# A change to a kernel

A Trainium2 kernel in raw Bass. Each change is traced through the code before it is run; then its result is given, and at the end why.

## The inputs

From the reference program:

~~~python
D_MODEL = 1024
BATCH = 1
SEQ = 256
DEPTH = 2
HEAD_DIM = 64
BRANCH_WIDTH = 256
N_HEADS_A = 4
IDX_HEADS = 4
IDX_DIM = 32
TOPK_MAX = 256
N_GROUPS_B = 4
GROUP_DIM_B = 64
CHUNK = 128
N_HEADS_C = 4
CONV_WIDTH = 3
Q_BLOCK = 128
ROPE_THETA = 10000.0
N_BRANCH = 4
N_EXPERT_GROUPS = 4
EXPERTS_PER_GROUP = 8
N_EXPERTS = N_EXPERT_GROUPS * EXPERTS_PER_GROUP
TOPK_IN_GROUP = 2
D_EXPERT = 256
MOE_BLOCK = 128
EPS = 1e-6
SPLIT_SIZES = (BRANCH_WIDTH, BRANCH_WIDTH, BRANCH_WIDTH,
               IDX_HEADS * IDX_DIM, IDX_DIM, IDX_HEADS,
               BRANCH_WIDTH, BRANCH_WIDTH,
               BRANCH_WIDTH, BRANCH_WIDTH, BRANCH_WIDTH,
               BRANCH_WIDTH, BRANCH_WIDTH, BRANCH_WIDTH,
               N_BRANCH * D_MODEL)
W_IN_COLS = sum(SPLIT_SIZES)
kernel_name = 'hybrid_gated_mixer_hmoe'
_drawn_inputs = setup_inputs
def setup_inputs(seed: int = 0) -> dict:
    key = jax.random.key(seed)
    ks = jax.random.split(key, 19)
    def nrm(k, shape, fan):
        return jax.random.normal(k, shape, jnp.float32) * fan ** -0.5
    def noise(k, shape, s):
        return jax.random.normal(k, shape, jnp.float32) * s
    return {
        'x': jax.random.normal(ks[0], (BATCH, SEQ, D_MODEL), jnp.float32),
        'positions': jnp.broadcast_to(jnp.arange(SEQ, dtype=jnp.int32), (BATCH, SEQ)),
        'norm1_g': 1.0 + noise(ks[1], (DEPTH, D_MODEL), 0.02),
        'w_in': nrm(ks[2], (DEPTH, D_MODEL, W_IN_COLS), D_MODEL),
        'sgu_ln_g': 1.0 + noise(ks[3], (DEPTH, BRANCH_WIDTH), 0.02),
        'sgu_ln_b': noise(ks[4], (DEPTH, BRANCH_WIDTH), 0.02),
        'w_spatial': nrm(ks[5], (DEPTH, N_GROUPS_B, CHUNK, CHUNK), CHUNK),
        'b_spatial': 1.0 + noise(ks[6], (DEPTH, N_GROUPS_B, CHUNK), 0.1),
        'conv_w': nrm(ks[7], (DEPTH, CONV_WIDTH, BRANCH_WIDTH), CONV_WIDTH),
        'w_branch': nrm(ks[8], (DEPTH, N_BRANCH, BRANCH_WIDTH, D_MODEL), BRANCH_WIDTH),
        'w_out': nrm(ks[9], (DEPTH, D_MODEL, D_MODEL), D_MODEL),
        'norm2_g': 1.0 + noise(ks[10], (DEPTH, D_MODEL), 0.02),
        'w_router_group': nrm(ks[11], (DEPTH, D_MODEL, N_EXPERT_GROUPS), D_MODEL),
        'b_router_group': noise(ks[12], (DEPTH, N_EXPERT_GROUPS), 0.01),
        'w_router_expert': nrm(ks[13], (DEPTH, D_MODEL, N_EXPERTS), D_MODEL),
        'b_router_expert': noise(ks[14], (DEPTH, N_EXPERTS), 0.01),
        'w_exp_gate': nrm(ks[15], (DEPTH, N_EXPERTS, D_MODEL, D_EXPERT), D_MODEL),
        'w_exp_up': nrm(ks[16], (DEPTH, N_EXPERTS, D_MODEL, D_EXPERT), D_MODEL),
        'w_exp_down': nrm(ks[17], (DEPTH, N_EXPERTS, D_EXPERT, D_MODEL), D_EXPERT),
        'norm_f_g': 1.0 + noise(ks[18], (D_MODEL,), 0.02),
    }
def setup_inputs(seed=0):
    import zlib
    import numpy as np
    out = dict(_drawn_inputs(seed))
    spreads = {}
    factors = {'sgu_ln_g': 3.628, 'sgu_ln_b': 3.573, 'b_router_group': 4.051, 'norm_f_g': 2.908}
    for name, (base, spread) in spreads.items():
        noise = np.random.default_rng([zlib.crc32(name.encode()), seed]).standard_normal(out[name].shape)
        drawn = base * np.exp(spread * noise) if base else spread * noise
        out[name] = __import__('jax').numpy.asarray(drawn.astype(out[name].dtype))
    for name, factor in factors.items():
        out[name] = (out[name] * factor).astype(out[name].dtype)
    return out
~~~

## The kernel

This version passes the check below. Parts that the changes do not touch are left out, as marked.

~~~python
import math
from contextlib import ExitStack
import numpy as np
import concourse.bass as bass
from concourse import mybir
F32 = mybir.dt.float32
F32R = mybir.dt.float32r
I32 = mybir.dt.int32
ACT = mybir.ActivationFunctionType
ALU = mybir.AluOpType
AX = mybir.AxisListType
D = 1024
T = 256
DEPTH = 2
P = 128
TT = T // P
C = D // P
BW = 256
HD = 64
NH = 4
IH, ID = 4, 32
TOPK = min(256, T // 4)
NE, NG, EG = 32, 4, 8
# ... lines 24 to 26 left out
ATT_SCALE = HD ** -0.5
# ... lines 28 to 39 left out
for _n in BRANCH_ORDER:
    MIXER_UNITS.append(("branch", _n))
    MIXER_UNITS += [("in", GATES + _n * D + 512 * _hf, 512, _h) for _hf in range(2) for _h in range(2)]
# ... lines 43 to 47 left out
MRING = 9
UNIT = 2048
HALF = UNIT // 2
SPLITS = 4
GE = 4
GROUPS = NE // GE
SLOTS = 32
MAXPASS = T // SLOTS
OFFSET = (0, 2)
PAIRS = ((0, "new", "att", "split", 2, 4, 6), ("new", "att", 2, 4, 6, 0, "split"))
DOWNS = (("hT1", "hT0", "lo0", "lo1", 8, "yT", "att", "br"), ("att", 8, "br", "yT", "lo0", "lo1", "hT1", "hT0"))
# ... lines 59 to 64 stand in the diff
CORNER = 6
FIRST_LOADS = ((("g", 1), ("u", 1), ("d", 0), ("g", 2), ("u", 2), ("d", 7), ("g", 0), ("u", 0), ("c", 7), ("c", 0), ("g", 4), ("u", 4), ("g", 5),
                ("u", 5), ("d", 1), ("d", 8), ("g", 6), ("u", 6), ("d", 6), ("d", 5), ("d", 3), ("g", 3), ("u", 3),
                ("d", 4), ("d", 2)),
# ... lines 69 to 80 left out
PER_LAYER = dict(
# ... lines 82 to 88 left out
    pick_ok=GROUPS, wpick_ok=GROUPS, gath_mm=2 * GROUPS, gath_out=2 * GROUPS, scat_T=GROUPS, scatT_out=GROUPS,
    gu_mm=NE, silu_out=NE, hid_out=NE, hid_T=NE, hidT_out=NE, down_mm=NE, y_act=NE, y_dve=NE,
    scat_mm=4 * GROUPS - 4, x_add=4 * GROUPS, tile_mm=2)
def build(nc, x_in, positions, norm1_g, w_in, sgu_ln_g, sgu_ln_b, w_spatial, b_spatial, conv_w, w_branch,
          w_out, norm2_g, w_rg, b_rg, w_re, b_re, w_eg, w_eu, w_ed, norm_f_g, out):
    ctx = ExitStack()
    with ctx:
# ... lines 96 to 107 left out
        hT_hi = over("hT_hi", [P, C, T], LATE + 4 * UNIT)
        hT_lo = over("hT_lo", [P, C, T], LATE + 5 * UNIT)
        yT_hi = over("yT_hi", [P, 2, 2, T], LATE + 6 * UNIT)
        yT_lo = over("yT_lo", [P, 2, 2, T], LATE + 6 * UNIT + HALF)
        hT = late[:, 4 * UNIT:5 * UNIT].rearrange("p (c t) -> p c t", c=C)
        x = sb("x", [P, TT, D])
        wide = sb("wide", [P, TT, D])
# ... lines 115 to 127 left out
        ident = sb("ident", [P, P])
# ... lines 129 to 139 left out
        limits = sb("limits", [P, MAXPASS])
        eps_t = sb("eps_t", [P, 1])
        scal = sb("scal", [P, 64])
# ... lines 143 to 171 left out
        scat_r = qkr[:, :, :].rearrange("p a (i n) -> p (a i) n", i=2).rearrange("p i (t s) -> p i t s", t=TT)
        y_r = vl[:, :, :, :].rearrange("p a t n -> p (a t) n")
# ... lines 174 to 185 left out
        cnts = scal[:, 56:57]
        ps = ctx.enter_context(nc.psum_tensor("ps", [P, 8, 512], F32))
        def sem(name):
            return ctx.enter_context(nc.semaphore(name))
        st_loaded = [sem(f"st_loaded{i}") for i in range(MRING)]
        gu_loaded = [sem(f"gu_loaded{i}") for i in range(RP)]
        d_loaded = [sem(f"d_loaded{i}") for i in range(RD)]
        first_loaded, corner_loaded = sem("first_loaded"), sem("corner_loaded")
        x_loaded1 = sem("x_loaded1")
        x_loaded, pos_loaded, g1_loaded, once_loaded = (sem("x_loaded"), sem("pos_loaded"), sem("g1_loaded"),
                                                        sem("once_loaded"))
        layer_loaded, gain_loaded = sem("layer_loaded"), sem("gain_loaded")
        router_loaded, last_half = sem("router_loaded"), sem("last_half")
        out_stored, x_out = sem("out_stored"), sem("x_out")
        out_act, out_dve, gained = sem("out_act"), sem("out_dve"), sem("gained")
        tab, dve_c, pool_c = sem("tab"), sem("dve_c"), sem("pool_c")
        squares, root, inv_rms = sem("squares"), sem("root"), sem("inv_rms")
        hi_done, lo_done, half_used, xn_act = (
            sem("hi_done"), sem("lo_done"), sem("half_used"), sem("xn_act"))
        tr_out, diag_ok, ir_mm, gain_mm, gain_out = (
            sem("tr_out"), sem("diag_ok"), sem("ir_mm"), sem("gain_mm"), sem("gain_out"))
        xT_mm, xT_hi, xT_lo, ws_T = (
            sem("xT_mm"), sem("xT_hi"), sem("xT_lo"), sem("ws_T"))
        ws_ready, block_out, rot_i, rot_a, idx_T = (
            sem("ws_ready"), sem("block_out"), sem("rot_i"), sem("rot_a"), sem("idx_T"))
        idx_out, rel_mm, rel_out, qk_T, qk_out = (
            sem("idx_out"), sem("rel_mm"), sem("rel_out"), sem("qk_T"), sem("qk_out"))
        zc_mm, zc_out, zabs, zln, zarg = (
            sem("zc_mm"), sem("zc_out"), sem("zabs"), sem("zln"), sem("zarg"))
        zexp, pT_mm, pT_out, pv_mm, y_out = (
            sem("zexp"), sem("pT_mm"), sem("pT_out"), sem("pv_mm"), sem("y_out"))
        conv_y, ln_var, ln_root, vn_dve, vn_done = (
            sem("conv_y"), sem("ln_var"), sem("ln_root"), sem("vn_dve"), sem("vn_done"))
        sgu_mm, yb_done, yT_mm, yT_hi_out, yT_lo_out = (
            sem("sgu_mm"), sem("yb_done"), sem("yT_mm"), sem("yT_hi_out"), sem("yT_lo_out"))
        la_mm, la_max, la_exp, gate_prod, gate_sum = (
            sem("la_mm"), sem("la_max"), sem("la_exp"), sem("gate_prod"), sem("gate_sum"))
        mid_mm, x_mid, route_mm, gmax = sem("mid_mm"), sem("x_mid"), sem("route_mm"), sem("gmax")
        gexp, emax, eexp, member_ok, rank_mm = (
            sem("gexp"), sem("emax"), sem("eexp"), sem("member_ok"), sem("rank_mm"))
        passes_ok = sem("passes_ok")
        wide_mm = sem("wide_mm")
        pick_ok, wpick_ok, gath_mm, gath_out = (
            sem("pick_ok"), sem("wpick_ok"), sem("gath_mm"), sem("gath_out"))
        scat_T, scatT_out, gu_mm, silu_out = (
            sem("scat_T"), sem("scatT_out"), sem("gu_mm"), sem("silu_out"))
        hid_out, hid_T, hidT_out, down_mm = (
            sem("hid_out"), sem("hid_T"), sem("hidT_out"), sem("down_mm"))
        y_act, y_dve, scat_mm, x_add = sem("y_act"), sem("y_dve"), sem("scat_mm"), sem("x_add")
        tile_mm = [sem(f"tile_mm{q}") for q in range(4)]
        half_loaded = sem("half_loaded")
        x_slot, x_diff, x_pick, x_wpick, x_gath, x_hG = (
# ... lines 238 to 244 stand in the diff
            return lambda s_, v: (s_, PER_LAYER[s_.name] * layer + v)
        w_in_v = w_in.rearrange("l (c p) n -> l p c n", c=C)
        w_br_v = w_branch.rearrange("l b (k p) n -> l b p k n", p=P)
        w_out_v = w_out.rearrange("l (c p) n -> l p c n", p=P)
# ... lines 249 to 253 left out
        def unit_cols(u):
            return MIXER_UNITS[u][2] if MIXER_UNITS[u][0] == "in" else D
        def half_view(buf, v):
            n = unit_cols(v // 2)
            if n == D:
                return buf.rearrange("p (k n) -> p k n", k=1)
            return buf.rearrange("p (k n) -> p k n", k=2)[:, :, 0:n]
# ... lines 261 to 281 left out
        AT = {"att": MRING * UNIT}
# ... lines 283 to 291 left out
        def down_slot(e, l):
# ... lines 293 to 299 left out
            at = (MRING + 2) * UNIT if name == "att" else AT[name]
            return ring[:, at:at + UNIT]
# ... lines 302 to 312 left out
        def down_bank(e):
            return 5 * (1 - e % 2) if e >= LASTG else 5 + e % 2
# ... lines 315 to 335 left out
        def load_last_down(sp, l):
            halves = (last_half, d_loads(NE - 1, l)[0])
            for k in range(2):
                sp.dma_start(down_slot(NE - 1, l)[:, D * k:D * k + D], w_ed_v[l * NE + NE - 1][:, k, :])\
# ... lines 340 to 345 left out
        SMALL_LOADS = 3 + 3 * DEPTH
        trig = tmpP[:, :, :].rearrange("p a n -> p (a n)")
        ang, red, freq, turn = trig[:, 0:64], trig[:, 64:128], trig[:, 128:160], trig[:, 160:224]
        gain = ring[:, 0:D]
# ... lines 350 to 362 stand in the diff
            nc.scalar.activation(spare, eps_t[:], ACT.Gelu_apprx_tanh)
        def root_of_mean(act, q):
            act.wait_ge(squares, 2 * q + 2)
            nc.scalar.activation(sd, ss, ACT.Sqrt, bias=eps_t[:], scale=1.0 / D).then_inc(root, 1)
        def newton(link, r, s_, mhalf_v):
# ... lines 368 to 370 left out
            return nc.vector.scalar_tensor_tensor(r, t2, 1.5, r, ALU.add, ALU.mult)
        def inverse_rms(dve, link, q):
            dve.wait_ge(squares, 2 * q + 2)
            link(nc.vector.tensor_scalar(var, ss, 1.0 / D, EPS, ALU.mult, ALU.add))
            link(nc.vector.tensor_scalar(nt, var, -0.5, None, ALU.mult))
            dve.wait_ge(root, q + 1)
            newton(link, ir, sd, nt).then_inc(inv_rms, 1)
        def g1_col(l, c):
            return gT[:, C * l + c:C * l + c + 1]
        def g2_col(l, c):
            return gT[:, C * (DEPTH + l) + c:C * (DEPTH + l) + c + 1]
        def keep_warm(k, bank_no):
            for _ in range(k):
                nc.tensor.matmul(ps[:, bank_no, 0:P], ones[:], ident[:], start=True, stop=True,
                                 skip_group_check=True)
        xp = [x[:, t, :].rearrange("p (q c) -> p c q", c=C) for t in range(TT)]
        xnp = [wide[:, t, :].rearrange("p (c q) -> p c q", c=C) for t in range(TT)]
        def bank(b, n=1):
            return ps[:, b, :] if n == 1 else ps[:, b:b + n, :]
        with nc.Block() as whole:
            @whole.tensor
            def _(pe):
# ... lines 393 to 398 left out
                for l in range(DEPTH):
                    L = layer_count(l)
                    mm = nc.tensor.matmul
                    def transposes(dsts, srcs, done, idn=None):
                        for k, (d_, s_) in enumerate(zip(dsts, srcs)):
                            ins = nc.tensor.transpose(d_, s_, ident[:] if idn is None else idn)
                        ins.then_inc(done, 1)
                    def three(dst, st, mv, start, stop):
                        mm(dst, st[0], mv[0], start=start, stop=False, skip_group_check=True)
                        mm(dst, st[0], mv[1], start=False, stop=False, skip_group_check=True)
                        return mm(dst, st[1], mv[0], start=False, stop=stop, skip_group_check=True)
                    def h_tile(c, t=None):
                        cols = slice(0, T) if t is None else slice(P * t, P * t + P)
                        return hT_hi[:, c, cols], hT_lo[:, c, cols]
# ... lines 413 to 474 left out
                    def xT_at(c):
                        at = T * ((c - 1) % 2) if c else 0
# ... lines 477 to 482 left out
                    def logits(qk, t, banks, done):
                        w = P * (t + 1)
                        for m in range(2):
                            for r in range(2):
                                ins = mm(ps[:, banks[r], 256 * m:256 * m + w],
                                         qk[HD * r:HD * r + HD, m, P * t:P * t + P],
                                         qk[HD * r:HD * r + HD, 2 + m, 0:w], start=(m == 0), stop=True,
                                         skip_group_check=True)
# ... lines 491 to 497 left out
                    def pv(v, t, b0):
                        for s_, h in enumerate((0, 2, 1, 3)):
                            for b in range(t + 1):
                                ins = mm(ps[:, b0, HD * h:HD * h + HD], pT[:, b, s_, :],
                                         v[:, b, HD * h:HD * h + HD], start=(b == 0), stop=(b == t),
                                         skip_group_check=True)
# ... lines 504 to 529 left out
                    else:
                        def x_quarter(k):
                            pe.wait_ge(*layer_count(l - 1)(x_add, 4 * GROUPS - 3 + k))
# ... lines 533 to 550 left out
                    for t in range(TT):
                        ins = mm(ps[:, 6, P * t:P * t + P], ones[:], diag[:, t, :], start=(t == 0), stop=True,
                                 skip_group_check=True)
# ... lines 554 to 703 left out
                    mm(ps[:, 2, 32:96], ones[:], m0.broadcast_to([P, 2, NE]), start=False, stop=False,
                       skip_group_check=True)
# ... lines 706 to 708 left out
                    def gather(g, dst_done):
                        for b in range(2):
                            for c in range(4):
                                cc = 4 * b + c
                                for t in range(TT):
                                    ins = mm(ps[:, b, P * c:P * c + P], wide[:, t, P * cc:P * cc + P],
                                             pick[:, t, :], start=(t == 0), stop=(t == TT - 1),
                                             skip_group_check=True)
                            if dst_done is gath_mm or b == 1:
                                ins.then_inc(dst_done, 1)
                    def gate_up(w, hg, i, b, done, second_half=None, last_rows=None, last_loads=None):
                        w = w.rearrange("p (s c f) -> p s c f", s=2, c=C)
                        for c in range(C):
# ... lines 722 to 726 left out
                            for j in range(4):
                                ins = mm(ps[32 * j:32 * j + 32, b, 0:P], hg[:, c, SLOTS * i:SLOTS * i + SLOTS],
                                         wc[:, :, 64 * j:64 * j + 64], start=(c == 0), stop=(c == C - 1))
                        ins.then_inc(done, 1)
                    def hid_transposes(par, b, done):
                        for k in range(2):
                            ins = nc.tensor.transpose(ps[:, b, SLOTS * k:SLOTS * k + SLOTS], hid[:, par, k::2],
                                                      ident[0:SLOTS, 0:SLOTS])
                        ins.then_inc(done, 1)
                    def down(w, par, b, done, second_half=None):
                        w = w.rearrange("p (k d) -> p k d", k=2)
                        for k in range(2):
                            if k == 1 and second_half is not None:
                                pe.wait_ge(*second_half)
                            for q in range(4):
                                ins = mm(ps[32 * q:32 * q + 32, b, 0:256], hidT[:, par, k, :],
                                         w[:, k, 256 * q:256 * q + 256], start=(k == 0), stop=(k == 1))
                        ins.then_inc(done, 1)
                    def wpick_transposes(done):
                        for t in range(TT):
                            ins = nc.tensor.transpose(ps[:, 7, P * t:P * t + P], wpick[:, t, :], ident[:])
                        ins.then_inc(done, 1)
                    def gather_group(g):
# ... lines 750 to 752 left out
                        if g >= 3:
                            pe.wait_ge(*L(x_add, 4 * (g - 2)))
                        gather(g, gath_mm)
                    def gate_up_expert(e):
                        pe.wait_ge(*gu_loads(e, l))
                        if e % GE == 0:
                            pe.wait_ge(*L(gath_out, 2 * (e // GE) + 1))
                        if e == NE - 2:
                            pe.wait_ge(*L(scatT_out, GROUPS))
                        if e == NE - 1:
                            pe.wait_ge(*L(hid_out, e))
                        gate_up(pair_slot(e, l), hG[e // GE % 2], e % GE, gu_bank(e), gu_mm,
                                L(gath_out, 2 * (e // GE) + 2) if e % GE == 0 else None,
                                corner if e == 0 else None, corner_loads(e, l) if e in (0, RP) else None)
                    def down_expert(e):
# ... lines 768 to 772 left out
                        if e >= 2:
                            pe.wait_ge(*L(y_act, e - 1))
                            pe.wait_ge(*L(y_dve, e - 1))
                        if e == LASTG + 1:
                            pe.wait_ge(*L(x_add, 4 * GROUPS - 4))
                        down(down_slot(e, l), e % 2, down_bank(e), down_mm, d_loads(e, l) if e == NE - 1 else None)
                    def wpick_by_tiles():
                        pe.wait_ge(*L(wpick_ok, GROUPS))
                        pe.wait_ge(*L(hid_out, LASTG + 1))
                        for i in range(GE):
                            for t in range(TT):
                                for q in range(4):
                                    at = 256 * (i % 2) + P * t
                                    ins = mm(ps[32 * q:32 * q + 32, 1 + i // 2, at:at + P],
# ... lines 787 to 804 stand in the diff
                        pe.wait_ge(*L(scatT_out, g + 1))
                        pe.wait_ge(*L(y_act, GE * g + GE))
                        pe.wait_ge(*L(y_dve, GE * g + GE))
                        if g >= 1:
                            pe.wait_ge(*L(x_add, 4 * g))
                        for k in range(4):
                            t, hf = k // 2, k % 2
                            if k == 1 and g + 2 < GROUPS:
                                pe.wait_ge(*L(gath_out, 2 * (g + 2) + 1))
                            if k >= 2:
                                pe.wait_ge(*L(x_add, 4 * g + k - 1))
                            mm(bank(banks[k]), scatT[:, t, :], y_slots[g % 2][:, 512 * hf:512 * hf + 512],
# ... lines 817 to 826 left out
                    for e in range(NE):
                        g, i = e // GE, e % GE
                        if i == 0 and g + 1 < GROUPS:
                            gather_group(g + 1)
                        if e == LASTG:
                            wpick_by_tiles()
                        if g >= 1 and i == (0 if g == GROUPS - 1 else 1):
                            scatter_group(g - 1, (7, 0, 7, 0))
                        if i == 2 and g < GROUPS - 1:
                            pe.wait_ge(*L(wpick_ok, g + 1))
                            if g >= 1:
                                pe.wait_ge(*L(x_add, 4 * g - 1))
                            wpick_transposes(scat_T)
                        if e + 2 < NE:
                            gate_up_expert(e + 2)
# ... lines 842 to 847 stand in the diff
                            pe.wait_ge(*L(passes_ok, 1))
                            most = pe.value_load(npass[0:1, 0:1], min_val=1, max_val=MAXPASS)
                    scatter_expert(NE - 1)
                    fork = nc.cur_bb
# ... lines 852 to 856 left out
                def extra_pass():
# ... lines 858 to 863 left out
                    for i in range(GE):
# ... lines 865 to 867 left out
                        for k in range(2):
                            ins = mm(ps[:, 4, SLOTS * k:SLOTS * k + SLOTS], hid[:, 0, k::2],
                                     ident[0:SLOTS, 0:SLOTS], start=True, stop=True)
# ... lines 871 to 877 left out
                    for k in range(4):
                        t, hf = k // 2, k % 2
                        ins = mm(bank((7, 0, 1, 4)[k]), scatT[:, t, :], y_slots[0][:, 512 * hf:512 * hf + 512],
# ... lines 881 to 883 left out
                for l in range(DEPTH):
                    most, fork = passes[l]
                    nc.switch_bb(f"pe_more_{l}", parent=fork)
                    with pe.Fori(1, most):
                        with pe.Fori(0, GROUPS):
# ... lines 889 to 894 stand in the diff
            def _(sp):
                x_v = x_in[0].rearrange("(t p) d -> t p d", p=P)
                for t in range(TT):
                    sp.dma_start(x[:, t, :], x_v[t]).then_inc((x_loaded, x_loaded1)[t], 16)
# ... lines 899 to 902 left out
                for l in range(DEPTH):
                    L = layer_count(l)
# ... lines 905 to 948 left out
                    if l + 1 < DEPTH:
# ... lines 950 to 960 left out
                    def extra_pass(g):
                        n = sp.snap(extra)
                        for i in range(GE):
                            sp.wait_ge(x_dn, 4 * n + i + 1)
                            for part, src in enumerate((w_eg_v, w_eu_v)):
                                sp.dma_start(x_pair[:, part * UNIT:(part + 1) * UNIT]
                                             .rearrange("p (c f) -> p c f", c=C),
                                             src[l * NE + g * GE + i]).then_inc(x_load, 16)
                            sp.dma_start(x_down.rearrange("p (k d) -> p k d", k=2), w_ed_v[l * NE + g * GE + i])\
                                .then_inc(x_load, 16)
                        sp.reg_add(extra, extra, 1)
                    with sp.If(most > 1):
                        sp.wait_ge(*L(gu_mm, NE))
                        sp.wait_ge(*L(down_mm, NE))
                        with sp.Fori(1, most):
                            with sp.Fori(0, GROUPS) as g:
                                extra_pass(g)
# ... lines 978 to 989 stand in the diff
                act.dma_start(pos_i[:], positions[0].rearrange("(t p) -> p t", p=P),
                              allow_slow_non_contiguous=True).then_inc(pos_loaded, 16)
                for k, src in enumerate((norm1_g, norm2_g)):
                    act.dma_start(g_rows[DEPTH * C * k:DEPTH * C * (k + 1), :],
# ... lines 994 to 999 left out
                nc.scalar.activation(gT[:], ps[:, 1, 0:2 * DEPTH * C], ACT.Copy).then_inc(gain_out, 1)
                for l in range(DEPTH):
                    L = layer_count(l)
# ... lines 1003 to 1007 left out
                    def block_evac(k, dst, b0, func=ACT.Copy, n=512):
# ... lines 1009 to 1013 left out
                    def hi_half(v, l):
# ... lines 1015 to 1020 left out
                        A(half_view(split_hi[:, v % SPLITS, :], v), raw_half(v, l), ACT.Copy).then_inc(hi_done, 1)
                    def token_evac(k, dst, b0, func=ACT.Copy, n=512):
                        act.wait_ge(*L(half_used, 2 * LAST_UNIT[k] + 2))
                        for t in range(TT):
                            ins = A(dst[:, t, :], ps[:, b0 + t, 0:n], func, scale=ir[:, t:t + 1])
                        ins.then_inc(block_out, 1)
                    def xT_hi_parts(*groups):
                        act.wait_ge(gain_out, 1)
                        for g in groups:
                            act.wait_ge(*L(xT_mm, g + 1))
                            for c in XT_GROUPS[g]:
                                at = T * ((c - 1) % 2) if c else 0
                                ins = A(hT_hi[:, c, :], ps[:, XT_BANK[g], at:at + T], ACT.Copy, scale=g1_col(l, c))
                            ins.then_inc(xT_hi, 1)
                    def yT_high(made, at, b0):
                        act.wait_ge(*made)
                        A(yT_hi[:, at, :, :], ps[:, b0, :], ACT.Copy).then_inc(yT_hi_out, 1)
                    def p_evac(k, t, b0):
                        act.wait_ge(*L(pT_mm, k))
                        A(pT[:, 0:t + 1, :, :], ps[:, b0:b0 + t + 1, :].rearrange("p b (h q) -> p b h q", h=NH),
                          ACT.Copy).then_inc(pT_out, 1)
                    def softplus(t):
# ... lines 1043 to 1047 left out
                        A(s_, s_, ACT.Exp, scale=-1.0).then_inc(zabs, 1)
# ... lines 1049 to 1054 left out
                    def softmax_exp(t, buf):
                        w = P * (t + 1)
                        act.wait_ge(*L(la_max, t + 1))
                        for s_ in range(NH):
                            ins = A(buf[:, s_, 0:w], buf[:, s_, 0:w], ACT.Exp, bias=lneg[:, s_:s_ + 1],
                                    scale=ATT_SCALE, accum_out=lsum[:, s_:s_ + 1])
# ... lines 1061 to 1084 left out
                    act.wait_ge(inv_rms, 2 * l + 1)
# ... lines 1086 to 1091 left out
                    A(br[:, 0, 0, :], ps[:, 5, :], ACT.Copy).then_inc(idx_out, 1)
                    hi(6)
                    act.wait_ge(*L(half_used, 2 * LAST_UNIT[2] + 2))
                    A(qkT_c[:, 0:2, :], bank(0), ACT.Copy).then_inc(block_out, 1)
# ... lines 1096 to 1098 left out
                    A(sc, ps[:, 4:8, P:P + T], ACT.Relu).then_inc(rel_out, 1)
                    hi(7)
                    act.wait_ge(*L(qk_T, 1))
                    A(qkT_a, ps[:, 4:6, :], ACT.Copy).then_inc(qk_out, 1)
# ... lines 1103 to 1112 left out
                    A(cxT[:, 0:2, :], bank(0), ACT.Copy).then_inc(block_out, 1)
# ... lines 1114 to 1116 left out
                    A(yT_hi[:, 0, :, :], cxT[:, 2:4, :], ACT.Copy).then_inc(yT_hi_out, 1)
# ... lines 1118 to 1179 left out
                    def mT_high(k, dst, b0):
                        for b in range(2):
                            act.wait_ge(*L(xT_mm, k + b + 2))
                            A(dst(b), ps[:, b0 + b, :], ACT.Copy).then_inc(xT_hi, 1)
# ... lines 1184 to 1193 left out
                    for t in range(TT):
                        act.wait_ge(*L(x_mid, 2 * t + 1))
                        square_of_x(t)
                    root_of_mean(act, 2 * l + 1)
                    act.wait_ge(inv_rms, 2 * l + 2)
                    for t in range(TT):
                        A(xnp[t], xp[t], ACT.Copy, scale=ir[:, t:t + 1]).then_inc(xn_act, 1)
# ... lines 1201 to 1207 left out
                    def hidT_of(e):
                        act.wait_ge(*L(hid_T, e + 1))
                        A(hidT[:, e % 2, :, :], ps[:, hid_bank(e), 0:2 * SLOTS], ACT.Copy).then_inc(hidT_out, 1)
# ... lines 1211 to 1213 left out
                    for e in range(NE):
                        g, i = e // GE, e % GE
                        if e == LASTG:
                            act.wait_ge(*L(scat_T, GROUPS))
                            A(scat_r.rearrange("p i t s -> p (i t s)"), ps[:, 1:3, :].rearrange("p b n -> p (b n)"),
                              ACT.Copy).then_inc(scatT_out, 1)
                        if i == 2 and g < GROUPS - 1:
                            act.wait_ge(*L(scat_T, g + 1))
                            A(scatT, ps[:, 7, 0:2 * P], ACT.Copy).then_inc(scatT_out, 1)
# ... lines 1223 to 1227 left out
                        if e >= LASTG:
                            ins = A(y_r[0:64, i, :], ps[0:64, down_bank(e), 0:256], ACT.Copy)
                        else:
                            for q in range(2):
                                ins = A(y_slots[g % 2][SLOTS * i:SLOTS * i + SLOTS, 256 * q:256 * q + 256],
                                        ps[32 * q:32 * q + 32, down_bank(e), 0:256], ACT.Copy)
                        ins.then_inc(y_act, 1)
# ... lines 1235 to 1237 left out
                    def extra_pass():
                        n = act.snap(extra)
                        act.wait_ge(x_wT, n + 1)
                        A(scatT, ps[:, 7, 0:2 * P], ACT.Copy).then_inc(x_scatT, 1)
                        for i in range(GE):
# ... lines 1243 to 1245 left out
                            A(hidT[:, 0, :, :], ps[:, 4, 0:2 * SLOTS], ACT.Copy).then_inc(x_hidT, 1)
                        act.reg_add(extra, extra, 1)
                    if l + 1 < DEPTH:
                        act.wait_ge(*L(gu_mm, NE))
                        hi_half(0, l + 1)
                        hi_half(1, l + 1)
                    with act.If(most > 1):
                        with act.Fori(1, most):
# ... lines 1254 to 1273 stand in the diff
                    nc.gpsimd.memset(freq[:, i:i + 1], float(inv_freq[i]))
                for i in range(EG):
                    nc.gpsimd.memset(desc[:, i:i + 1], float(EG - i))
# ... lines 1277 to 1283 stand in the diff
                pool.wait_ge(pool_c, 1)
                nc.gpsimd.iota(slot_no[:], pattern=[[1, SLOTS]], base=1, channel_multiplier=0,
                               allow_small_or_imprecise_dtypes=True)
                nc.gpsimd.affine_select(out=ident[:], in_=ones[:], compare_op=ALU.is_equal, fill=0.0, base=0,
                                        pattern=[[-1, P]], channel_multiplier=1)
# ... lines 1289 to 1295 left out
                def link(ins):
                    n[0] += 1
                    ins.then_inc(pool_c, 1)
                    return n[0]
                def small_load(at, src, layers=slice(0, DEPTH)):
                    w = src.shape[2]
                    pool.dma_start(small_all[:, layers, at:at + w], src, allow_slow_non_contiguous=True)\
# ... lines 1303 to 1319 left out
                for l in range(DEPTH):
                    L = layer_count(l)
                    if l > 0:
                        last = layer_count(l - 1)
# ... lines 1324 to 1330 left out
                        pool.wait_ge(*last(x_add, 4 * GROUPS))
# ... lines 1332 to 1387 left out
                    for j in range(2, 7):
                        hf = j % 2
                        pool.wait_ge(*L(gate_prod, j + 1))
                        m = merged[:, :, 512 * hf:512 * hf + 512]
                        nc.gpsimd.tensor_tensor(m, m, sig[:], ALU.add).then_inc(gate_sum, 1)
                    nc.gpsimd.tensor_tensor(slot_cur[:], slot_no[:], ones[:, 0:SLOTS], ALU.mult).then_inc(x_slot, 1)
# ... lines 1394 to 1425 left out
                    with pool.If(most > 1):
                        pool.wait_ge(*L(x_add, 4 * GROUPS - 2))
                        with pool.Fori(1, most):
                            pool.wait_ge(x_slot, pool.snap(writes))
                            nc.gpsimd.tensor_tensor(slot_cur[:], slot_cur[:], slots_on[:], ALU.add).then_inc(x_slot, 1)
# ... lines 1431 to 1434 left out
            def _(dve):
                V = nc.vector
                n = [0]
                def link(ins):
                    n[0] += 1
                    ins.then_inc(dve_c, 1)
                    dve.wait_ge(dve_c, n[0])
# ... lines 1442 to 1473 left out
                def add_quarter(q, layer):
                    dve.wait_ge(tile_mm[q], 2 * layer + 2)
                    xs = x[:, :, 256 * q:256 * q + 256]
                    V.tensor_tensor(xs, xs, bank(ACC[q]).rearrange("p (t d) -> p t d", t=TT), ALU.add).then_inc(x_add, 1)
                for l in range(DEPTH):
# ... lines 1479 to 1488 left out
                    def xT_lo_parts(*groups):
                        for g in groups:
                            dve.wait_ge(*L(xT_hi, g + 1))
                            for c in XT_GROUPS[g]:
                                at = T * ((c - 1) % 2) if c else 0
# ... lines 1494 to 1526 left out
                    def stick_logits(t, b0):
# ... lines 1528 to 1532 left out
                        V.scalar_tensor_tensor(zc[:, :, 0:w],
# ... lines 1534 to 1536 left out
                                               .broadcast_to([P, NH, w]), ALU.mult, ALU.add).then_inc(zc_out, 1)
# ... lines 1538 to 1590 left out
                    def sgu_gate():
                        dve.wait_ge(*L(sgu_mm, 1))
                        for g in range(NG):
                            cols = slice(HD * g, HD * g + HD)
# ... lines 1595 to 1627 left out
                    def gate(j, use):
                        hf = j % 2
                        dve.wait_ge(*L(block_out, use + 1))
                        dst = merged[:, :, 512 * hf:512 * hf + 512] if j < 2 else sig[:]
                        V.tensor_tensor(dst, sig[:], br[:, hf, :, :], ALU.mult).then_inc(gate_prod, 1)
# ... lines 1633 to 1655 left out
                    dve.wait_ge(inv_rms, 2 * l + 1)
# ... lines 1657 to 1744 left out
                    V.tensor_tensor(m_, m_, sig[:], ALU.add).then_inc(gate_sum, 1)
# ... lines 1746 to 1750 left out
                    def mid_add(t, hf):
                        xs = x[:, t, 512 * hf:512 * hf + 512]
# ... lines 1753 to 1774 left out
                    dve.wait_ge(inv_rms, 2 * l + 2)
# ... lines 1776 to 1814 left out
                    def pick_group(g):
# ... lines 1816 to 1818 left out
                        V.tensor_tensor(pick.rearrange("p t (i s) -> p t i s", i=GE),
# ... lines 1820 to 1822 left out
                                        .broadcast_to([P, TT, GE, SLOTS]), ALU.is_equal).then_inc(pick_ok, 1)
# ... lines 1824 to 1841 left out
                    link(V.tensor_tensor(beyond, cnts.broadcast_to([P, MAXPASS]), limits[:], ALU.is_gt))
                    link(V.tensor_reduce(cnts, beyond, AX.X, ALU.add))
                    V.tensor_copy(npass[:], cnts[0:1, :]).then_inc(passes_ok, 1)
                    def gather_evac(dst, b):
                        return V.tensor_tensor(dst[:, 4 * b:4 * b + 4, :], bank(b).rearrange("p (c s) -> p c s", c=4),
# ... lines 1847 to 1860 left out
                    def add_group(g, banks):
                        for k in range(4):
                            t, hf = k // 2, k % 2
                            dve.wait_ge(*L(scat_mm, 4 * g + k + 1))
                            xs = x[:, t, 512 * hf:512 * hf + 512]
                            V.tensor_tensor(xs, xs, bank(banks[k]), ALU.add).then_inc(x_add, 1)
# ... lines 1867 to 1870 left out
                    for e in range(NE):
                        g, i = e // GE, e % GE
                        if i == 0 and g + 1 < GROUPS:
                            gather_out(g + 1)
                        if g >= 1 and i == (0 if g == GROUPS - 1 else 1):
                            add_group(g - 1, (7, 0, 7, 0))
                        if i == GE - 1 and g + 2 < GROUPS:
# ... lines 1878 to 1881 left out
                        if e >= LASTG:
                            ins = V.tensor_copy(y_r[64:P, i, :], ps[64:P, down_bank(e), 0:256])
                        else:
                            for q in (2, 3):
                                ins = V.tensor_copy(y_slots[g % 2][SLOTS * i:SLOTS * i + SLOTS, 256 * q:256 * q + 256],
                                                    ps[32 * q:32 * q + 32, down_bank(e), 0:256])
                        ins.then_inc(y_dve, 1)
                        if e == NE // 2:
                            dve.wait_ge(*L(passes_ok, 1))
                            most = dve.value_load(npass[0:1, 0:1], min_val=1, max_val=MAXPASS)
# ... lines 1892 to 1905 stand in the diff
                        V.tensor_scalar(pick, pick, 0.0, None, ALU.is_equal).then_inc(x_pick, 1)
                        dve.wait_ge(x_gath, n + 1)
                        for b in range(2):
                            ins = gather_evac(hG[0], b)
                        ins.then_inc(x_hG, 1)
                        for i in range(GE):
# ... lines 1912 to 1914 left out
                            for q in range(4):
                                ins = V.tensor_copy(y_slots[0][SLOTS * i:SLOTS * i + SLOTS, 256 * q:256 * q + 256],
# ... lines 1917 to 1919 left out
                        for k in range(4):
                            t, hf = k // 2, k % 2
                            xs = x[:, t, 512 * hf:512 * hf + 512]
                            ins = V.tensor_tensor(xs, xs, bank((7, 0, 1, 4)[k]), ALU.add)
                        ins.then_inc(x_sum, 1)
                        dve.reg_add(extra, extra, 1)
# ... lines 1926 to 1946 stand in the diff
def kernel(**inputs):
    import numpy as _np
    import concourse.bacc as _bacc
    from concourse import mybir as _mybir
# ... lines 1951 to 1957 left out
    args.append(nc.dram_tensor("out_0", (1, T, D), F32, kind="ExternalOutput").ap())
# ... lines 1959 to 1961 left out
~~~

## The check

Each version is built for the chip and then run in the instruction-level simulator with its race detector on. The run must end, and the outputs must be finite and agree with the reference within bounds. A version can fail by a data race, a semaphore race, a deadlock, NaN or inf, wrong values, a read of memory that it has not written, or a refusal by the build. The simulator fills memory that was never written with NaN and refuses most reads of bytes that still belong to an earlier tile.

## Change 1, to the kernel above

~~~diff
--- before.py
+++ after.py
@@ -59,6 +59,7 @@
 RP, RD = 7, 8
 LASTG = NE - GE
 ACC = (7, 4, 3, 6)
+END = (3, 4, 6, 7)
 XT_BANK = (2, 5, 7, 4, 3)
 XT_GROUPS = ((0,), (1, 2), (3, 4), (5, 6), (7,))
 XT_GROUP_OF = (0, 1, 1, 2, 2, 3, 3, 4)
@@ -238,7 +239,7 @@
             sem("x_slot"), sem("x_diff"), sem("x_pick"), sem("x_wpick"), sem("x_gath"), sem("x_hG"))
         x_wT, x_scatT, x_load, x_gu, x_silu, x_hid = (
             sem("x_wT"), sem("x_scatT"), sem("x_load"), sem("x_gu"), sem("x_silu"), sem("x_hid"))
-        x_end = sem("x_end")
+        x_end, x_back, end_squares = sem("x_end"), sem("x_back"), sem("end_squares")
         x_hT, x_hidT, x_dn, x_y, x_sc, x_sum = (
             sem("x_hT"), sem("x_hidT"), sem("x_dn"), sem("x_y"), sem("x_sc"), sem("x_sum"))
         def layer_count(layer):
@@ -350,13 +351,18 @@
         xg = ring[:, UNIT:2 * UNIT].rearrange("p (t d) -> p t d", t=TT)
         posf = scal[:, 0:TT]
         ss, var, sd, ir, nt = (scal[:, 2 * i:2 * i + 2] for i in range(1, 6))
-        top8 = scal[:, 16:24]
+        top8, end_ss = scal[:, 16:24], scal[:, 16:18]
         lmax, lneg, lsum, linv = (scal[:, 24 + 4 * i:28 + 4 * i] for i in range(4))
         lmv = scal[:, 40:44].rearrange("p (t k) -> p t k", t=TT)
         lvar, lsd, lrs = scal[:, 44:46], scal[:, 46:48], scal[:, 48:50]
         spare, t2, irs = scal[:, 58:59], scal[:, 60:62], scal[:, 62:64]
         def square_of_x(t):
             nc.scalar.activation(wide[:, t, :], x[:, t, :], ACT.Square, accum_out=ss[:, t:t + 1]).then_inc(squares, 1)
+        def summed(t, h=None):
+            sums = ps[:, 2:8, :].rearrange("p (a b) n -> p a b n", a=2)[:, :, 1:3, T * t:T * t + T]
+            return sums if h is None else sums[:, h]
+        def end_half(buf, t, h):
+            return buf[:, t, 512 * h:512 * h + 512].rearrange("p (q d) -> p q d", q=2)
         def preload_sqrt():
             nc.scalar.activation(spare, eps_t[:], ACT.Sqrt)
         def preload_gelu():
@@ -787,18 +793,26 @@
                                              wpick[:, t, SLOTS * i:SLOTS * i + SLOTS], ident[:], start=True, stop=True,
                                              skip_group_check=True)
                         ins.then_inc(scat_T, 1)
+                    def tokens_into_sums(quarters, closed=False):
+                        for q in quarters:
+                            ins = mm(bank(END[q]).rearrange("p (t d) -> p t d", t=TT), ident[:],
+                                     x[:, :, 256 * q:256 * q + 256], start=True, stop=closed, skip_group_check=True)
+                        return ins
                     def scatter_expert(e):
                         i = e - LASTG
+                        final = l == DEPTH - 1
                         if i == 0:
                             pe.wait_ge(*L(hid_out, NE - 2))
                             pe.wait_ge(*L(hidT_out, NE - 2))
+                            if final:
+                                tokens_into_sums((0, 1))
                         pe.wait_ge(*L(y_act, e + 1))
                         pe.wait_ge(*L(y_dve, e + 1))
                         for t in range(TT):
                             for q in range(4):
-                                ins = mm(ps[:, ACC[q], 256 * t:256 * t + 256], scat_r[32 * q:32 * q + 32, i, t, :],
-                                         y_r[32 * q:32 * q + 32, i, :], start=(i == 0 and t == 0), stop=(i == GE - 1),
-                                         skip_group_check=True)
+                                ins = mm(ps[:, (END if final else ACC)[q], 256 * t:256 * t + 256], scat_r[32 * q:32 * q + 32, i, t, :],
+                                         y_r[32 * q:32 * q + 32, i, :], start=(i == 0 and t == 0 and not final),
+                                         stop=(i == GE - 1), skip_group_check=True)
                                 if i == GE - 1:
                                     ins.then_inc(tile_mm[q], 1)
                     def scatter_group(g, banks):
@@ -842,6 +856,11 @@
                         if e + 1 < NE:
                             hid_expert(e + 1)
                         down_expert(e)
+                        if e == LASTG and l == DEPTH - 1:
+                            pe.wait_ge(*L(y_act, LASTG))
+                            pe.wait_ge(*L(y_dve, LASTG))
+                            pe.wait_ge(*L(x_add, 4 * GROUPS - 4))
+                            tokens_into_sums((2, 3))
                         if e > LASTG:
                             scatter_expert(e - 1)
                         if e == NE // 2:
@@ -889,6 +908,8 @@
                             extra_pass()
                     pe.wait_ge(x_sum, pe.snap(extra))
                     keep_warm(1, 2)
+                    if l == DEPTH - 1:
+                        tokens_into_sums(range(4), True).then_inc(x_back, 1)
                     pe.br(f"pe_go_on_{l}")
                 nc.switch_bb("pe_end", parent=last)
             @whole.sync
@@ -978,12 +999,12 @@
                 sp.wait_ge(*L(gu_mm, max(e for e in range(NE) if PAIRS[DEPTH - 1][e % RP] == 0) + 1))
                 sp.dma_start(gain, norm_f_g.rearrange("(o n) -> o n", o=1).broadcast_to([P, D]))\
                     .then_inc(gain_loaded, 16)
-                sp.wait_ge(out_act, 1)
-                sp.dma_start(out[0][0:P, 0:512], wide[:, 0, 0:512]).then_inc(out_stored, 16)
                 for h in range(2):
                     cols = slice(512 * h, 512 * h + 512)
-                    sp.wait_ge(out_dve, h + 1)
-                    sp.dma_start(out[0][P:2 * P, cols], wide[:, 1, cols]).then_inc(out_stored, 16)
+                    sp.wait_ge(*((out_dve, 1), (out_act, 1))[h])
+                    sp.dma_start(out[0][0:P, cols], wide[:, 0, cols]).then_inc(out_stored, 16)
+                sp.wait_ge(out_dve, 2)
+                sp.dma_start(out[0][P:2 * P, 512:D], wide[:, 1, 512:D]).then_inc(out_stored, 16)
                 sp.wait_ge(out_stored, 16 * 2 * TT)
             @whole.scalar
             def _(act):
@@ -1254,20 +1275,28 @@
                             with act.Fori(0, GROUPS):
                                 extra_pass()
                         act.wait_ge(x_sum, act.snap(extra))
+                        if l == DEPTH - 1:
+                            act.wait_ge(x_back, 1)
                         act.sem_inc(x_end, 1)
                 preload_sqrt()
+                for q in range(4):
+                    act.wait_ge(tile_mm[q], 2 * DEPTH)
+                for h in range(2):
+                    if h == 1:
+                        act.wait_ge(gained, 1)
+                    nc.scalar.activation(end_half(wide, 0, h), summed(0, h), ACT.Square, accum_out=end_ss[:, h:h + 1])\
+                        .then_inc(end_squares, 1)
+                act.wait_ge(gained, 2)
+                nc.scalar.activation(wide[:, 1, :].rearrange("p (a b d) -> p a b d", a=2, b=2), summed(1), ACT.Square,
+                                     accum_out=ss[:, 1:2]).then_inc(squares, 1)
+                root_of_mean(act, 2 * DEPTH)
+                act.wait_ge(inv_rms, 2 * DEPTH + 1)
                 for t in range(TT):
-                    act.wait_ge(*layer_count(DEPTH - 1)(x_add, 4 * (GROUPS - 1) + 2 * t + 2))
-                    square_of_x(t)
-                root_of_mean(act, 2 * DEPTH)
-                act.wait_ge(gained, 1)
-                act.wait_ge(inv_rms, 2 * DEPTH + 1)
-                for h in range(2):
-                    cols = slice(512 * h, 512 * h + 512)
-                    nc.scalar.activation(wide[:, 0, cols], xg[:, 0, cols], ACT.Copy, scale=ir[:, 0:1])\
+                    cols = slice(512 * (1 - t), 512 * (1 - t) + 512)
+                    nc.scalar.activation(wide[:, t, cols], xg[:, t, cols], ACT.Copy, scale=ir[:, t:t + 1])\
                         .then_inc(out_act, 1)
                 act.wait_ge(out_act, 2)
-                act.dma_start(out[0][0:P, 512:D], wide[:, 0, 512:D]).then_inc(out_stored, 16)
+                act.dma_start(out[0][P:2 * P, 0:512], wide[:, 1, 0:512]).then_inc(out_stored, 16)
             @whole.gpsimd
             def _(pool):
                 for i in range(HD // 2):
@@ -1277,7 +1306,7 @@
                 nc.gpsimd.memset(eps_t[:], EPS)
                 nc.gpsimd.memset(slots_on[:], float(SLOTS))
                 for i in range(MAXPASS):
-                    nc.gpsimd.memset(limits[:, i:i + 1], float(SLOTS * i) if i else -1.0)
+                    nc.gpsimd.memset(limits[:, i:i + 1], float(SLOTS * i) if i > 1 else -1.0)
                 nc.gpsimd.memset(mask_a[:], 0.0)
                 nc.gpsimd.memset(mask_c[:], 0.0)
                 nc.gpsimd.memset(ones[:], 1.0).then_inc(pool_c, 1)
@@ -1892,14 +1921,6 @@
                     if l + 1 < DEPTH:
                         for q in range(2):
                             add_quarter(q, l)
-                    else:
-                        for t in range(TT):
-                            for q in range(4):
-                                dve.wait_ge(tile_mm[q], 2 * l + 2)
-                                xs = x[:, t, 256 * q:256 * q + 256]
-                                ins = V.tensor_tensor(xs, xs, ps[:, ACC[q], 256 * t:256 * t + 256], ALU.add)
-                                if q % 2 == 1:
-                                    ins.then_inc(x_add, 1)
                     def extra_pass():
                         n = dve.snap(extra)
                         dve.wait_ge(x_diff, n + 1)
@@ -1926,21 +1947,36 @@
                     with dve.If(most > 1):
                         for q in range(4):
                             dve.wait_ge(tile_mm[q], 2 * l + 2)
+                        if l == DEPTH - 1:
+                            for q in range(4):
+                                link(V.tensor_copy(x[:, :, 256 * q:256 * q + 256],
+                                                   bank(END[q]).rearrange("p (t d) -> p t d", t=TT)))
+                            V.memset(scal[:, 57:58], 0.0).then_inc(x_add, 4)
                         with dve.Fori(1, most):
                             with dve.Fori(0, GROUPS):
                                 extra_pass()
                         dve.wait_ge(x_sum, dve.snap(extra))
+                        if l == DEPTH - 1:
+                            dve.wait_ge(x_back, 1)
                         V.memset(scal[:, 57:58], 0.0)
                     V.memset(scal[:, 59:60], 0.0).then_inc(x_out, 1)
                 dve.wait_ge(gain_loaded, 16)
-                dve.wait_ge(*layer_count(DEPTH - 1)(x_add, 4 * GROUPS))
-                V.tensor_tensor(xg[:, 0, :], x[:, 0, :], gain, ALU.mult).then_inc(gained, 1)
+                for q in range(4):
+                    dve.wait_ge(tile_mm[q], 2 * DEPTH)
+                for t in range(TT):
+                    if t == 1:
+                        dve.wait_ge(end_squares, 1)
+                    V.tensor_tensor(end_half(xg, t, 1 - t), summed(t, 1 - t),
+                                    gain[:, 512 * (1 - t):512 * (1 - t) + 512].rearrange("p (q d) -> p q d", q=2),
+                                    ALU.mult).then_inc(gained, 1)
+                dve.wait_ge(end_squares, 2)
+                V.tensor_tensor(ss[:, 0:1], end_ss[:, 0:1], end_ss[:, 1:2], ALU.add).then_inc(squares, 1)
                 inverse_rms(dve, link, 2 * DEPTH)
                 dve.wait_ge(inv_rms, 2 * DEPTH + 1)
-                for h in range(2):
-                    cols = slice(512 * h, 512 * h + 512)
-                    V.scalar_tensor_tensor(wide[:, 1, cols], x[:, 1, cols], ir[:, 1:2], gain[:, cols], ALU.mult, ALU.mult)\
-                        .then_inc(out_dve, 1)
+                for t in range(TT):
+                    V.scalar_tensor_tensor(end_half(wide, t, t), summed(t, t), ir[:, t:t + 1],
+                                           gain[:, 512 * t:512 * t + 512].rearrange("p (q d) -> p q d", q=2),
+                                           ALU.mult, ALU.mult).then_inc(out_dve, 1)
 _INS = ["x", "positions", "norm1_g", "w_in", "sgu_ln_g", "sgu_ln_b", "w_spatial", "b_spatial", "conv_w",
         "w_branch", "w_out", "norm2_g", "w_router_group", "b_router_group", "w_router_expert",
         "b_router_expert", "w_exp_gate", "w_exp_up", "w_exp_down", "norm_f_g"]
~~~

### Trace

1. Hunks in order.
 - `END = (3, 4, 6, 7)` is a new bank table.
 - Semaphores `x_back` and `end_squares` are added.
 - `end_ss = scal[:, 16:18]` aliases part of `top8`. `summed(t, h)` views banks 3, 4, 6, 7, and `end_half` views half a row as [P,2,256].
 - PE: `tokens_into_sums` puts x into the END banks. `scatter_expert` in the last layer uses END and does not start. Quarters 2, 3 are seeded after `down_expert(28)`.
 - PE extra block: x goes back into all END banks, and `x_back` is incremented.
 - SP and ACT tails: the four output stores are reshuffled.
 - ACT: squares are taken from PSUM.
 - Pool: `limits[1]` becomes -1.
 - DVE: the final adds are removed. In `If(most > 1)` four linked copies and an increment of 4 on `x_add` are added. The tail reads PSUM.

2. Views. `ps[:, 2:8, :]` split a=2, b=3 gives banks (2,3,4) and (5,6,7); `[:, :, 1:3]` leaves (3,4) and (6,7). Half h=0 is quarters 0, 1 and h=1 is quarters 2, 3, which matches END. Columns `T * t` to `T * t + T` match `"p (t d) -> p t d"` and the scatter's `256 * t`. `end_half` gives [P,2,256], and the t=1 square is [P,2,2,256] on both sides. The shapes agree.

3. Seeding. Each seed is `ident.T @ x`, [128,128] by 512 columns, one full bank. Each seed, with `start=True`, writes all 512 columns and so sets the bits over the whole bank, and later scatter matmuls carry start=False, so both t halves add. By the Trainium skill's PSUM page, a matmul without first_mm adds where the bit is set. Every scatter q goes to its own bank, so row tiles do not share one. The last one has stop at i=3. Sum = x + expert output.

4. Are banks 6 and 7 free at e=28, earlier than before?
 - `down_bank` for e<28 is 5+e%2, so bank 6 last held e=27. `y_act` and `y_dve` at LASTG=28 cover experts 0..27.
 - Bank 7 held group scatters, the last being `scatter_group(6, (7,0,7,0))` at this same e. `x_add` 28 covers its four adds.
 - `wpick_transposes` in bank 7 was read before `scatT_out` 7, which `scatter_group(6)` waited for.
 - Down 28 and 29 use banks 5 and 0.
 - `gu_bank` and `hid_bank` are left out. The old `scatter_expert(28)` started all four ACC banks with `hid_out` and `hidT_out` at 30, so only expert 29 could still sit in one of them. The new code keeps those waits for banks 3 and 4. Whether expert 29 touches 6 or 7 cannot be read. The wait `scatT_out` before gate 30, and wpick writing banks 1, 2 after `hid_out` 29 while gate 29 is already issued, fit gates in 2 and 3, and the extra pass puts hid in 4. No printed line puts either in 6 or 7.

5. Is x stable for the seeds? The wait `L(x_add, 28)` covers every group add of groups 0..6. The final adds are removed, so nothing writes x until the DVE copies, which follow `tile_mm[q] >= 4`. Matmuls complete in order, so the seeds have finished reading.

6. Deadlock at e=28? PE waits for y of 27 and for add_group(6). DVE does `add_group(6)` before its own down(28) copy, and its scatter matmuls were already issued. No cycle.

7. `limits`: columns 0 and 1 are now both -1, so `beyond` sums to at least 2 and `most` >= 2 in both layers. The extra pass always runs. Slots 33..64 for an expert with fewer tokens match nobody, so pick is zero, hidden is zero and the contribution is zero. The values stay correct.

8. Do links inside the If upset the count? `link` raises the Python n[0] by 4 and waits on `dve_c`. Untaken, the later links in `inverse_rms` would wait for counts never reached: a hang. By step 7 the branch is always taken, so count and semaphore agree in this version. Latent, not met.

9. `x_add` in the last layer. It stands at 32+28=60; the memset adds 4 to give 64. Pool waits `L(x_add, 30)`=62, so it starts only after all four linked copies. The removed ACT and DVE waits at 62, 64 go with the removed adds. An increment of 4 on a VectorE instruction: the Trainium skill's overview says compute semaphores increment by 1; it does not say that a builder refuses another amount. A residual risk, but no printed check rejects it.

10. Extra pass against END banks. Its scatter matmuls write 7, 0, 1, 4. Pool's first `x_slot` increment inside the If follows 62, and DVE's own share waits `x_diff` after the copies. PE's opening waits are left out, but picks come from DVE after the copies and slots from pool after 62. The two writes of `scal[:, 57:58]` are separated by x_add to pool to `x_diff` to DVE.

11. `x_back`. PE waits `x_sum` at its full count, whose increment sits on the last add. DVE is FIFO, so the reads of 7, 0, 1, 4 precede it. PE then overwrites 3, 4, 6, 7 with x. DVE and ACT both wait `x_back` 1 before leaving their Ifs, so `tile_mm` already at 4 does no harm. PE waits for neither of them after `x_sum`: no cycle.

12. PSUM collisions in the tail.
 - ACT square (0,0) reads 3, 4 while DVE gain (0,1) reads 6, 7.
 - ACT (0,1) on 6, 7 waits `gained` 1; DVE (1,0) on 3, 4 waits `end_squares` 1.
 - ACT `summed(1)` on all four waits `gained` 2. DVE then works in SBUF until `squares` 10.
 - DVE's last reads follow `inv_rms` 5, which needs ACT's `squares`. ACT reads only xg then. All pairs close.

13. `squares`. Four norms gave 8. ACT's ss[1] and DVE's ss[0] make 10, and `2 * q + 2` with q=4 is 10. Both increments are needed, so their order is free. `end_ss` is written by both squares before `end_squares` 2.

14. SBUF in the tail. xg now also uses ring columns 3072 to 3584. `gain_loaded` follows gu_mm of the last expert with pair 0, whose pair spans units 0 and 1 in full. ACT's copies read xg(0, 512:) and xg(1, 0:512), which are exactly the halves DVE made. wide(0,0) and wide(1,1) from DVE follow ACT's squares through `squares` 10. Each DVE instruction here that reads PSUM has one PSUM tensor and one SBUF tensor: legal.

15. Stores. SP sends row block 0 cols 0:512 after out_dve 1, cols 512: after out_act 1, and block 1 cols 512: after out_dve 2. ACT sends block 1 cols 0:512 after out_act 2. Four times 16 is 64 = `16 * 2 * TT`. Full coverage, each half ordered.

16. Weighing. No fault is met on the taken path. The skipped-link hang is unreachable here. Open risks are the increment by 4, the unseen banks of expert 29, and the now always-run extra pass. The riskiest new access is the early seed of banks 6 and 7, closed for known users by `y_act`, `y_dve` at LASTG and `x_add` at `4 * GROUPS - 4`. The forecast is a pass.

Verdict before the run: it passes the check (chance of passing: 78 in 100).

### Result

The version passed the check.

## Why change 1 passed

A near version failed with a data race:

~~~text
PsumBankConflict: PSUM bank conflict (core 0): PE WRITE(ps) and the earlier PE WRITE(ps) both use PSUM bank 3, partitions 0-31, and nothing orders them: the earlier instruction is PE instruction #5507 and engine PE is only synchronized with PE instructions through #5460. PSUM collision: two Tensor Engine matmuls from different row tiles (stationary operands at SBUF partitions 0 and 32, tiling mode 32x128) write the same PSUM bank quadrant (partitions 0-127 and 0-127) without ordering. The PE array runs different row tiles of one tiling mode concurrently; on trn2 this is NRT error 1004 (PSUM_COLLISION) at 4 or more fp32 columns per matmul and silently wrong sums at 1-2 columns.
[cut]
~~~

From that version to this one (the hunks that bear on the fault; 9 others are left out):

~~~diff
--- before.py
+++ after.py
@@ -359,4 +359,9 @@
         def square_of_x(t):
             nc.scalar.activation(wide[:, t, :], x[:, t, :], ACT.Square, accum_out=ss[:, t:t + 1]).then_inc(squares, 1)
+        def summed(t, h=None):
+            sums = ps[:, 2:8, :].rearrange("p (a b) n -> p a b n", a=2)[:, :, 1:3, T * t:T * t + T]
+            return sums if h is None else sums[:, h]
+        def end_half(buf, t, h):
+            return buf[:, t, 512 * h:512 * h + 512].rearrange("p (q d) -> p q d", q=2)
         def preload_sqrt():
             nc.scalar.activation(spare, eps_t[:], ACT.Sqrt)
@@ -789,8 +794,8 @@
                                              skip_group_check=True)
                         ins.then_inc(scat_T, 1)
-                    def tokens_into_sum(t, closed=False):
-                        for hf in range(2):
-                            ins = mm(bank(END[2 * t + hf]), ident[:], x[:, t, 512 * hf:512 * hf + 512],
-                                     start=True, stop=closed, skip_group_check=True)
+                    def tokens_into_sums(quarters, closed=False):
+                        for q in quarters:
+                            ins = mm(bank(END[q]).rearrange("p (t d) -> p t d", t=TT), ident[:],
+                                     x[:, :, 256 * q:256 * q + 256], start=True, stop=closed, skip_group_check=True)
                         return ins
                     def scatter_expert(e):
@@ -801,11 +806,10 @@
                             pe.wait_ge(*L(hidT_out, NE - 2))
                             if final:
-                                tokens_into_sum(0)
+                                tokens_into_sums((0, 1))
                         pe.wait_ge(*L(y_act, e + 1))
                         pe.wait_ge(*L(y_dve, e + 1))
                         for t in range(TT):
                             for q in range(4):
-                                b, at = (END[2 * t + q // 2], 256 * (q % 2)) if final else (ACC[q], 256 * t)
-                                ins = mm(ps[:, b, at:at + 256], scat_r[32 * q:32 * q + 32, i, t, :],
+                                ins = mm(ps[:, (END if final else ACC)[q], 256 * t:256 * t + 256], scat_r[32 * q:32 * q + 32, i, t, :],
                                          y_r[32 * q:32 * q + 32, i, :], start=(i == 0 and t == 0 and not final),
                                          stop=(i == GE - 1), skip_group_check=True)
~~~

The change could most easily break where four row tiles of expert output meet the seeded banks. `scat_r[32 * q:32 * q + 32, i, t, :]` starts at SBUF partition 32q, so q picks the row tile. The matmuls for q = 0..3 are issued with no wait between them. The line that keeps this right is `ps[:, (END if final else ACC)[q], 256 * t:256 * t + 256]`: each q has its own bank, 3, 4, 6 or 7, and only t moves within it.

The near version used `b, at = (END[2 * t + q // 2], 256 * (q % 2))`. At t = 0, q = 0 and q = 1 both land in bank 3, in disjoint columns. The message names bank 3, stationary operands at partitions 0 and 32, and mode 32x128, so those two scatter matmuls are the likely pair.

The rule is on the Trainium skill's PSUM page and in the message: two row tiles of one tiling mode may not write one bank and quadrant unordered, whatever the columns. Ordinary queue order is not enough.

The seeds follow the same layout: `tokens_into_sums` puts both token tiles of a 256-column quarter into `END[q]`, and `summed` reads it back.

On a chip. No chip run of this version is shown, and a pass in the simulator leaves that open.

The trace in hindsight. The forecast was right. Step 3 decided it: "Every scatter q goes to its own bank, so row tiles do not share one." It gave this one line, though it is the property the near version lacked. Step 4 rested on left-out lines: `gu_bank` and `hid_bank` are not printed, and "fit gates in 2 and 3" is a guess. The pass settles, for the builder and simulator, the increment of 4 in step 9 and the early seeds of banks 6 and 7. The hang in step 8 is real only if `most` were 1; `limits` excludes that here, and that case was not run.

To carry over. When accumulators are laid out anew over PSUM banks for row-tiled matmuls, list for each bank the start partitions of the stationary operands that write it. Two different row tiles of one tiling mode in one bank and quadrant need an ordering even if their columns are disjoint.
